# A change to a kernel

A Trainium2 kernel in raw Bass. Each change is traced through the code before it is run; then its result is given, and at the end why.

## The inputs

From the reference program:

~~~python
D_MODEL = 1024
BATCH = 1
SEQ = 512
DEPTH = 2
N_ATTN_HEADS = 4
QK_NOPE_DIM = 128
QK_ROPE_DIM = 64
QK_HEAD_DIM = QK_NOPE_DIM + QK_ROPE_DIM
V_HEAD_DIM = 128
Q_RANK = 256
KV_RANK = 128
ATTN_WIDTH = N_ATTN_HEADS * V_HEAD_DIM
ROPE_THETA = 10000.0
Q_BLOCK = 128
CONV_CH = 512
CONV_WIDTH = 31
CONV_PAD = CONV_WIDTH // 2
D_MIX = ATTN_WIDTH + CONV_CH
IN_WIDTH = Q_RANK + KV_RANK + QK_ROPE_DIM + 2 * CONV_CH
N_EXPERTS = 16
CAPACITY_FACTOR = 2
EXPERT_FF = 1024
N_MOD = 6
EPS = 1e-6
DEPTH_2 = 1
N_MEM = 256
CHUNK = 128
A_GROUPS = 8
A_WIDTH = 1024
A_GROUP_DIM = A_WIDTH // A_GROUPS
B_HEADS = 10
B_WIDTH = 1280
B_HEAD_DIM = B_WIDTH // B_HEADS
CONV_WIDTH_2 = 4
LRU_C = 8.0
C_HEADS = 4
C_HEAD_DIM = 256
C_WIDTH = C_HEADS * C_HEAD_DIM
N_BRANCH = 3
IN_WIDTH_2 = 2 * A_WIDTH + 2 * B_WIDTH + C_WIDTH + N_BRANCH * D_MODEL
SPLIT_POINTS = (A_WIDTH, 2 * A_WIDTH, 2 * A_WIDTH + B_WIDTH, 2 * A_WIDTH + 2 * B_WIDTH,
                2 * A_WIDTH + 2 * B_WIDTH + C_WIDTH)
def setup_inputs(seed=0):
    out = dict(first_inputs(seed))
    for name, value in second_inputs(seed + 1).items():
        if name != "x":
            out[name + "_2"] = value
    return out
def setup_inputs(seed=0):
    import zlib
    import numpy as np
    out = dict(_drawn_inputs(seed))
    spreads = {}
    factors = {'q_latent_g': 8.0,
     'kv_latent_g': 3.834,
     'q_head_g': 7.658,
     'k_head_g': 7.41,
     'conv_b': 5.205,
     'conv_norm_b': 8.0}
    for name, (base, spread) in spreads.items():
        noise = np.random.default_rng([zlib.crc32(name.encode()), seed]).standard_normal(out[name].shape)
        drawn = base * np.exp(spread * noise) if base else spread * noise
        out[name] = __import__('jax').numpy.asarray(drawn.astype(out[name].dtype))
    for name, factor in factors.items():
        out[name] = (out[name] * factor).astype(out[name].dtype)
    return out
~~~

## The kernel

This version passes the check below. Parts that the changes do not touch are left out, as marked.

~~~python
import math
from contextlib import ExitStack
import concourse.bass as bass
from concourse import mybir
F32 = mybir.dt.float32
I32 = mybir.dt.int32
ALU = mybir.AluOpType
ACT = mybir.ActivationFunctionType
AX_X = mybir.AxisListType.X
P = 128
D = 1024
KT = D // P
S = 512
TT = S // P
# ... lines 15 to 19 left out
CONV_CH, TAPS = 512, 31
CT = CONV_CH // P
PAD = TAPS // 2
YW = S + 2 * PAD
EXPERTS, CAP = 16, 64
PAIRS = EXPERTS // 2
# ... lines 26 to 31 left out
HALF = 512
# ... lines 33 to 99 left out
def load_ada(sp, A, M, n, c, ahead):
    w_ada = A["w_ada"][bass.ds(n, 1)].rearrange("a (k p) n -> p (a k) n", p=P)
    sp.dma_start(ada_place(M, c), w_ada[:, :, HALF * c:HALF * (c + 1)]).then_inc(ahead["ada"][c], 16)
def load_input(sp, A, M, n, landed):
    w = A["w_in"][bass.ds(n, 1)].rearrange("a (k p) n -> p (a k) n", p=P)
    for i, c0 in enumerate(input_columns()[0:4]):
        sp.dma_start(input_weights(M["ring"], i), w[:, :, c0:c0 + P]).then_inc(landed[i // 2], 16)
# ... lines 107 to 130 left out
def prologue(nc, A, sem, M):
    ahead = dict(tables=sem("tables_out"), rows=sem("ahead_rows"), ada=[sem(f"ada_in{i}") for i in range(4)],
                 slot_in=[sem(f"slot_in{i}") for i in range(SLOTS)], rows_in2=sem("rows_in2"), rows2=M["scr"][:, 3, 0:2 * P], chunk=[first_mixer_chunk(M, i) for i in range(SLOTS)], mem=tuple(memory_halves(M)), halves=first_halves(M))
    ps, const, xT = M["ps"], M["const"], M["xT"]
    ident = const[:, C_IDENT:C_IDENT + P]
    x_tok, scr = M["ring"][:, 0:TT * D].rearrange("p (t d) -> p t d", t=TT), M["scr"]
# ... lines 137 to 143 left out
        sem(n) for n in ("x_turned", "c_turned", "x_kept", "c_act", "ones_set"))
    angle_ready, p_step, p_act, p_sq = sem("angle_ready"), sem("p_step"), sem("p_act"), sem("p_sq")
    sq = M["hy"][:, KT * S:2 * KT * S].rearrange("p (k n) -> p k n", k=KT)
    with nc.Block() as block:
# ... lines 148 to 156 left out
        def _(pe):
            pe.wait_ge(const_in, 16)
            pe.wait_ge(c_in, 16)
            pe.transpose(ps[:, 7, 0:KT], c_rows[0:KT, :], ident[0:KT, 0:KT]).then_inc(c_turned, 1)
# ... lines 161 to 220 left out
def layer(nc, A, sem, M, l, ahead):
    ps, const, xT, ring, scr = M["ps"], M["const"], M["xT"], M["ring"], M["scr"]
    ident, rot = const[:, C_IDENT:C_IDENT + P], const[:, C_ROT:C_ROT + P]
# ... lines 224 to 228 left out
    hy, h_tok, one_hot_T = M["hy"], M["h_tok"], M["one_hot_T"]
# ... lines 230 to 234 left out
    CHUNK = TT * D
    ada = [ada_place(M, i) for i in ADA_PLACES]
    ada_row = [one_hot_T[:, CHUNK + i * P:CHUNK + (i + 1) * P] for i in range(4)]
    c_rep = one_hot_T[:, CHUNK + 4 * P:CHUNK + 4 * P + KT * GROUP].rearrange("p (k n) -> p k n", k=KT)
    w_in_high = [M["one_hot_T_r"][:, i * KT * P:(i + 1) * KT * P].rearrange("p (k n) -> p k n", k=KT) for i in range(3)]
# ... lines 240 to 244 left out
    w_in, w_in_low = ([input_weights(M[n], i) for i in range(IN_TILES)] for n in ("ring", "ring_r"))
    w_out = ring[:, 3 * CHUNK:5 * CHUNK].rearrange("p (k n) -> p k n", k=KT)
    w_out_low = M["ring2_r"][:, 0:2 * CHUNK].rearrange("p (k n) -> p k n", k=KT)
    w_out_high = [M[n][:, a:a + CHUNK].rearrange("p (k n) -> p k n", k=4)[:, k, :] for n, a in (("ring2_r", 2 * CHUNK), ("one_hot_T_r", 0)) for k in range(4)]
    mix_low, mix_high = h_low, h_high
    MIX_ORDER = (0, 1, 2, 4, 5, 6, 7, 3)
# ... lines 251 to 257 stand in the diff
    qn, qr, kn, kr = cut(ring, 0, 4), cut(ring, 4, 2), cut(ring, 6, 4), cut(ring, 10, 2)
    V, PT, prob = cut(ring, 12, 4), cut(ring, 16, 4), cut(ring, 20, 3)
    ypad = h_tok[:, 0:CT * YW].rearrange("p (c n) -> p c n", c=CT)
    w_r = h_tok[:, CT * YW:CT * YW + KT * GROUP].rearrange("p (k n) -> p k n", k=KT)
    cq = h_tok[:, 2560:2560 + 1024].rearrange("p (k n) -> p k n", k=2)
    ckv = h_tok[:, 3584:4096]
    sqs, acc, sig, krg = cut(one_hot_T, 0, 11), cut(one_hot_T, 11, 4), one_hot_T[:, 15 * HALF:16 * HALF], M["krg"]
    h_tok3 = h_tok[:].rearrange("p (t d) -> p t d", t=TT)
    ohT = M["hy_r"][:, 2 * D:2 * D + 2 * S].rearrange("p (e n) -> p e n", e=2)
    ye_hi, ye_lo = (M["one_hot_T_r"][:, EXPERTS * S // 2 + i * D:EXPERTS * S // 2 + (i + 1) * D] for i in range(2))
    ROT_BANKS, V_BANKS = (4, 5, 0), (5, 0, 1, 5)
    x_sq = hy[:, KT * S:2 * KT * S].rearrange("p (k n) -> p k n", k=KT)
    SCATTER_BANKS, LAST_BANKS = (0, 5, 6, 7, 0, 5, 6, 7), (1, 2, 0, 3, 5, 0, 3, 5)
    GATHER_BANKS = (0, 5)
    stat = M["stat"]
    mx, nmx, rsum, rrs, rqs, rqk = (stat[:, a:b] for a, b in ((0, 16), (16, 32), (32, 48), (48, 64), (64, 80), (80, 112)))
    root, head_rms, kd = M["krg"][:, 0:P], rin[:, 2, :], rin[:, 3, :]
    root2 = scr[:, 3, 0:2 * P]
    rowsA, rowsB = vector_rows(M)
    mem_tok = one_hot_T[:, EXPERTS * S - MT * D:EXPERTS * S].rearrange("p (t d) -> p t d", t=MT)
    memT = hy[:, KT * S + KT * MEM:KT * S + 2 * KT * MEM].rearrange("p (k m) -> p k m", k=KT)
# ... lines 279 to 281 left out
    lg, aff, top8, rankT = (M[n] for n in ("lg", "aff", "top8", "rankT"))
    work, affT, rank = (hy[0:EXPERTS, i * S:(i + 1) * S] for i in range(3))
    lgT = scr[:, 0, 0:2 * P]
    w_rs = h_tok[:, 2560:2560 + KT * GROUP].rearrange("p (k n) -> p k n", k=KT)
    x_rms, x_inv = nmx[:, 0:TT], nmx[:, TT:2 * TT]
    rbias = M["rbias"]
# ... lines 288 to 298 stand in the diff
    uq_in, w_out_in, w_r_in = sem("uq_in"), sem("w_out_in"), sem("w_r_in")
    w_in_first, w_in_split, w_in_ready, h_split, h_low_ready, w_out_split, w_out_ready, mix_split, mix_ready = (
        sem(n) for n in ("w_in_first", "w_in_split", "w_in_ready", "h_split", "h_low_ready", "w_out_split", "w_out_ready", "mix_split", "mix_ready"))
    n_sq, n_ss, n_root, n_inv, n_bc, n_xn, h_ready = (sem(n) for n in ("n_sq", "n_ss", "n_root", "n_inv", "n_bc", "n_xn", "h_ready"))
# ... lines 303 to 305 left out
        sem(n) for n in ("qk_mm", "qk_ev", "rot_mm", "roped", "head_ss", "head_root", "head_cols", "kd_ready", "kb_mm", "qk_ready"))
    s_done, nm_ready, exp_done, inv_ready, prob_ready, t_done, pt_ev, pv_done, pv_ev = (
        sem(n) for n in ("s_done", "nm_ready", "exp_done", "inv_ready", "prob_ready", "t_done", "pt_ev", "pv_done", "pv_ev"))
# ... lines 309 to 321 stand in the diff
        sem(n) for n in ("mem_in", "mem_step", "mem_var", "mem_root", "mem_norm", "mem_mm", "mem_vec", "memT_ready", "memT_split", "kv_split"))
    kv_high, kv_low = first_halves(M)
    def expert_chunk(e, j):
        if isinstance(e, int) and e == 0:
# ... lines 326 to 332 stand in the diff
    with nc.Block() as block:
        @block.sync
        def _(sp):
            w_ada = at("w_ada").rearrange("a (k p) n -> p (a k) n", p=P)
            w = at("w_in").rearrange("a (k p) n -> p (a k) n", p=P)
            def ada_chunk(c):
                before = max(b for b in range(c) if ADA_PLACES[b] == ADA_PLACES[c])
                sp.wait_ge(ada_used, before + 1)
                sp.dma_start(ada[c], w_ada[:, :, HALF * c:HALF * (c + 1)]).then_inc(ada_in[ADA_PLACES[c]], 16)
            load_input(sp, A, M, l, w_in_in)
            ada_chunk(4)
            for piece, then in ((2, (5,)), (CT, (6,)), (3, range(7, 12))):
# ... lines 345 to 347 left out
                else:
                    sp.wait_ge(ahead["tables"], 16)
                    sp.dma_start(ring[:, CHUNK:CHUNK + KT * first].rearrange("p (k n) -> p k n", k=KT), w[:, :, 0:first]).then_inc(w_in_in[piece], 16)
# ... lines 351 to 355 left out
            sp.dma_start(ring[:, TABLES:TABLES + 2 * S], A["rope"]).then_inc(uq_in, 16)
# ... lines 357 to 360 left out
            def load(e, j):
                name, k = ("w_gate", "w_up", "w_down")[j // 2], 4 * (j % 2)
                w = A[name][bass.ds(l, 1), bass.ds(e, 1)].rearrange("a e (k p) n -> p (a e k) n", p=P)
                place, landed, _ = expert_chunk(e, j)
                sp.dma_start(place, w[:, k:k + 4]).then_inc(landed, 16)
            sp.wait_ge(pv_done, HEADS)
            for j in (1, 2, 3):
                load(0, j)
# ... lines 369 to 375 stand in the diff
                load(1 + (n + EARLY) // 6, (n + EARLY) % 6)
            with sp.If(l < DEPTH - 1):
                load_rows(sp, A, M, (l + 1) % DEPTH, ahead)
            with sp.If(l > DEPTH - 2):
                sp.wait_ge(chunk_used, 8)
# ... lines 381 to 383 left out
            def shifted(e, j):
                sp.wait_ge(chunk_used, 6 * e + (j - 5))
                load(e, j)
            for j in range(EARLY, 6):
                shifted(2, j)
            with sp.Fori(3, EXPERTS) as e:
                for j in range(6):
                    shifted(e, j)
# ... lines 392 to 400 stand in the diff
                load_mixer(sp, A, M, ahead)
        @block.gpsimd
        def _(pool):
            pool.wait_ge(w_in_in[0], 32)
            for i in range(2):
                pool.tensor_copy(w_in_high[i], w_in[i]).then_inc(w_in_first, 1)
            pool.wait_ge(ada_used, 4)
# ... lines 408 to 417 stand in the diff
                for kt in range(KT):
                    pool.wait_ge(memT_split, kt + 1)
                    pool.tensor_tensor(memT_low[:, kt, :], memT[:, kt, :], memT_high[:, kt, :].bitcast(F32), ALU.subtract)
        @block.tensor
        def _(pe):
# ... lines 423 to 426 left out
            def broadcast(bank, x):
                for g in range(TT):
                    first = ident[:, GROUP * g:GROUP * g + 1].to_broadcast([P, P])
                    mm = pe.matmul(ps[:, bank, g * P:(g + 1) * P], first, x, start=True, stop=True)
                return mm
            def sum_and_route(kt):
                pe.wait_ge(n_sq, kt + 1)
                grouped_sum(0, 0, scr[:, kt % 4, :], kt == 0, kt == KT - 1).then_inc(n_ss, 1)
# ... lines 435 to 439 left out
                mm.then_inc(r_mm, 1)
            pe.wait_ge(ahead["rows"], 16 * 13 * (l + 1))
            pe.transpose(ps[:, 5, 0:NVEC], rowsA[0:NVEC, :], ident[0:NVEC, 0:NVEC]).then_inc(rowsT_done, 1)
            pe.transpose(ps[:, 7, 0:TAPS * CT], rowsB[0:TAPS * CT, :], ident[0:TAPS * CT, 0:TAPS * CT]).then_inc(rowsT_done, 1)
# ... lines 444 to 450 left out
            def ada_turn(c, bank):
                pe.wait_ge(ada_rows, c + 1)
                pe.transpose(ps[:, bank, (c % 4) * P:(c % 4 + 1) * P], ada_row[c % 4], ident).then_inc(ada_cols, 1)
# ... lines 454 to 463 left out
            for at_tile, i in enumerate(IN_ORDER):
# ... lines 465 to 497 left out
                if at_tile == 9:
                    pe.wait_ge(ada_rows, 12)
                    for k in range(3):
                        pe.wait_ge(lat_sq, k + 1)
                        grouped_sum(6, P * (k // 2), scr[:, k, :], k != 1, k != 0).then_inc(lat_ss, 1)
# ... lines 503 to 507 left out
            def rotate(i, bank):
                pe.matmul(ps[:, bank, :], rot, krg[:] if i == 0 else qr[:, i - 1, :], start=True, stop=True).then_inc(rot_mm, 1)
# ... lines 510 to 591 left out
            for i in range(4 * HEADS + 3):
# ... lines 593 to 635 left out
                if i == 13:
                    pe.wait_ge(cinv, 1)
                    broadcast(7, scr[:, 0, 0:P]).then_inc(cbc, 1)
# ... lines 639 to 651 left out
            pe.wait_ge(rT_kept, 2)
            for n in range(2):
                turn = pe.transpose(ps[:, 1, n * P:(n + 1) * P], lgT[:, n * P:(n + 1) * P], ident)
            turn.then_inc(r_done, 1)
            def turn_rows(i):
                t, g = i // 2, i % 2
                if i >= 4:
                    pe.wait_ge(htok_ev, i - 3)
                for b in range(4):
                    kt = 4 * g + b
                    mm = pe.transpose(ps[:, 2 + i % 4, b * P:(b + 1) * P], xT[:, kt, t * P:(t + 1) * P], ident)
                mm.then_inc(htok_mm, 1)
            for i in range(4):
                turn_rows(i)
            pe.wait_ge(aff_ready, 1)
            for t in range(TT):
                mm = pe.transpose(ps[0:EXPERTS, 6, t * P:(t + 1) * P], aff[:, t, :], ident)
            mm.then_inc(affT_done, 1)
            for i in range(4, 2 * TT):
                turn_rows(i)
            pe.wait_ge(rank_ready, 1)
            for t in range(TT):
# ... lines 674 to 699 stand in the diff
                one_hot = ohT[:, bass.ds(n % 2, 1), :].rearrange("p a n -> p (a n)")
                for dt in tiles:
                    tile, bank = slice(dt * P, (dt + 1) * P), banks[dt]
                    if dt >= again:
# ... lines 704 to 710 left out
            def expert(n, r, first, last):
                e = 2 * n + r
                for j in range(4):
                    if r == 0 and j < 2:
                        pe.wait_ge(xe_ready, 2 * n + (j + 1))
# ... lines 716 to 722 left out
                    mm.then_inc(chunk_used, 1)
                if r == 0 and not first:
                    pe.wait_ge(st_free, n + 2)
# ... lines 726 to 728 left out
                if r == 1 and not last:
                    gather(n + 1)
                pe.wait_ge(hid_ready, e + 1)
                for b in range(4):
                    mm = pe.transpose(ps[:, 3, b * P:(b + 1) * P], hid[:, b * P:(b + 1) * P], ident)
                mm.then_inc(hidT_mm, 1)
                if r == 0 and not first:
# ... lines 736 to 742 stand in the diff
                    weights, landed, count = expert_chunk(e, j)
                    pe.wait_ge(landed, count)
                    for k in range(4):
                        at_f = k * P + CAP * (j - 4)
                        for half in range(2):
                            mm = pe.matmul(ps[CAP * half:CAP * (half + 1), 4, :], hidT[:, at_f:at_f + CAP],
                                           weights[:, k, half * HALF:(half + 1) * HALF], start=(j == 4 and k == 0), stop=(j == 5 and k == 3))
# ... lines 750 to 756 stand in the diff
                expert(n, 0, False, False)
                expert(n, 1, False, False)
            expert(PAIRS - 1, 0, False, True)
            expert(PAIRS - 1, 1, False, True)
            def turn_memory(kt):
                bank, col = MEM_AT[kt]
                for t in range(MT):
                    mm = pe.transpose(ps[:, bank, col + t * P:col + (t + 1) * P], mem_tok[:, t, kt * P:(kt + 1) * P], ident)
                return mm
            with pe.If(l > DEPTH - 2):
                pe.wait_ge(mem_norm, MT)
                pe.wait_ge(st_free, PAIRS + 1)
                turn_memory(0)
                pe.transpose(ps[:, 6, MEM:MEM + 2 * KT], rowsA[0:2 * KT, :], ident[0:2 * KT, 0:2 * KT]).then_inc(mem_mm, 1)
# ... lines 771 to 773 left out
            with pe.If(l > DEPTH - 2):
# ... lines 775 to 780 left out
                pe.wait_ge(x2_ready, KT * (PAIRS - 1) + 1)
                turn_memory(7).then_inc(mem_mm, 1)
                for dt in range(KT):
                    pe.wait_ge(x2_ready, KT * (PAIRS - 1) + (dt + 1))
# ... lines 785 to 790 left out
        def _(act):
            act.activation(root, ps[:, SQ_SUM, 0:P], ACT.Sqrt, bias=eps, scale=1.0 / D).then_inc(n_root, 1)
            def ada_kept(c, bank):
# ... lines 794 to 796 left out
                act.activation(ada_row[c % 4], ps[:, bank, 0:P], ACT.Copy).then_inc(ada_rows, 1)
            def w_in_split_tile(at_tile):
# ... lines 799 to 803 left out
                if i < IN_TILES - 1:
                    act.activation(high, w_in[i], ACT.Copy).then_inc(w_in_split, 1)
                else:
                    act.activation(high.rearrange("p k (a n) -> p k a n", a=2),
                                   w_in[i].unsqueeze(2).to_broadcast([P, KT, 2, ROPE]), ACT.Copy).then_inc(w_in_split, 1)
# ... lines 809 to 811 left out
            for kt in range(KT):
                act.wait_ge(n_xn, kt + 1)
                act.activation(hT[:, kt, :], hT[:, kt, :], ACT.Identity, bias=mod[:, SHIFT1 + kt:SHIFT1 + kt + 1],
                               scale=smod[:, kt:kt + 1]).then_inc(h_ready, 1)
                act.wait_ge(h_ready, kt + 1)
                act.activation(h_high[:, kt, :], hT[:, kt, :], ACT.Copy).then_inc(h_split, 1)
            w_in_split_tile(2)
            for at_tile, i in enumerate(IN_ORDER):
# ... lines 820 to 827 left out
                if 2 * CT <= i < 11:
                    n = i - 2 * CT
                    act.activation(scr[:, n, :], ps[:, bank, :], ACT.Square).then_inc(lat_sq, 1)
                    act.activation(cq[:, n, :] if n < 2 else ckv, ps[:, bank, :], ACT.Copy).then_inc(act_proj, 1)
                if i == 11:
                    act.activation(sqs[:, 10, :], ps[:, bank, :], ACT.Square)
                    act.activation(krg[:], ps[:, bank, :], ACT.Identity, scale=vec[:, KRG:KRG + 1]).then_inc(act_proj, 1)
                if at_tile + 3 < IN_TILES:
                    w_in_split_tile(at_tile + 3)
                if at_tile == 9:
                    for n, width in enumerate((Q_RANK, KV_RANK)):
                        act.wait_ge(lat_ss, 3)
                        act.activation(root2[:, n * P:(n + 1) * P], ps[:, 6, n * P:(n + 1) * P], ACT.Sqrt, bias=eps, scale=1.0 / width).then_inc(lat_root, 1)
            for i in range(10):
                act.wait_ge(qk_mm, i + 1)
                src = ps[:, i % 6, :]
                if i < 6 and i % 3 < 2:
                    h = 2 * (i // 3) + i % 3
                    act.activation(sqs[:, h, :], src, ACT.Square)
                    act.activation(qn[:, h, :], src, ACT.Identity, scale=vec[:, QHG:QHG + 1]).then_inc(qk_ev, 1)
                elif i < 6:
                    act.activation(sqs[:, 4 + i // 3, :], src, ACT.Square)
                    act.activation(qr[:, i // 3, :], src, ACT.Identity, scale=vec[:, QRG:QRG + 1]).then_inc(qk_ev, 1)
                else:
                    act.activation(sqs[:, i, :], src, ACT.Square)
                    act.activation(kn[:, i - 6, :], src, ACT.Identity, scale=vec[:, KHG:KHG + 1]).then_inc(qk_ev, 1)
            act.activation(scr[:, 3, 1:2], eps, ACT.Sqrt)
            act.wait_ge(head_ss, 1)
            act.activation(head_rms, ps[:, 6, :], ACT.Sqrt, bias=eps, scale=1.0 / QK).then_inc(head_root, 1)
            for t, bank in enumerate(V_BANKS):
                act.wait_ge(qk_mm, 10 + t + 1)
                act.activation(V[:, t, :], ps[:, bank, :], ACT.Copy).then_inc(qk_ev, 1)
            act.activation(scr[:, 3, 0:1], eps, ACT.Exp)
            for i in range(4 * HEADS + 4):
# ... lines 862 to 867 left out
                if 1 <= i <= 4 * HEADS:
                    act.wait_ge(inv_ready, i)
                    act.activation(prob[:, (i - 1) % 3, :], prob[:, (i - 1) % 3, :], ACT.Copy, scale=rrs[:, i - 1:i]).then_inc(prob_ready, 1)
                j = i - 2
                if 0 <= j < 4 * HEADS:
# ... lines 873 to 875 left out
                    act.activation(PT[:, :, (j % TT) * P:(j % TT + 1) * P], ps[:, 3 + j % 2, :].rearrange("p (c n) -> p c n", c=TT), ACT.Copy).then_inc(pt_ev, 1)
                if i in (8, 9):
                    for c in (2 * (i - 8), 2 * (i - 8) + 1):
                        act.wait_ge(cdev, c + 1)
                        act.activation(scr[:, c, :], acc[:, c, :], ACT.Square).then_inc(csq, 1)
                if i == 11:
                    act.wait_ge(cvar, 1)
                    act.activation(scr[:, 0, 0:P], ps[:, 7, 0:P], ACT.Sqrt, bias=eps, scale=1.0 / CONV_CH).then_inc(croot, 1)
                if 3 <= i < 3 + KT:
# ... lines 885 to 887 left out
                    act.activation(w_out_high[kt], w_out[:, kt, :], ACT.Copy).then_inc(w_out_split, 1)
                if i == 4 * HEADS + 1:
                    for c in range(CT):
                        act.wait_ge(cnorm, c + 1)
                        act.activation(mix[:, HEADS + c, :], acc[:, c, :], ACT.Silu, bias=vec[:, CNB + c:CNB + c + 1], scale=vec[:, CNG + c:CNG + c + 1]).then_inc(cmix, 1)
                        act.wait_ge(cmix, c + 1)
                        act.activation(mix_high[:, HEADS + c, :], mix[:, HEADS + c, :], ACT.Copy).then_inc(mix_split, 1)
                if i >= 7 and i % TT == 3:
                    h = (i - 7) // TT
                    act.wait_ge(pv_done, h + 1)
                    act.activation(mix_high[:, h, :], ps[:, 5, :], ACT.Copy).then_inc(mix_split, 1)
                    act.activation(mix[:, h, :], ps[:, 5, :], ACT.Copy).then_inc(pv_ev, 1)
            act.activation(root[:, 0:1], eps, ACT.Sqrt)
            for kt in range(KT):
# ... lines 902 to 904 left out
                act.activation(scr[:, kt % 4, :], xT[:, kt, :], ACT.Square).then_inc(n_sq, 1)
            act.wait_ge(r_done, 1)
            act.activation(x_rms, ps[:, 1, P:2 * P].rearrange("p (t n) -> p t n", t=TT)[:, :, 0], ACT.Sqrt, bias=eps, scale=1.0 / D).then_inc(n_root, 1)
            act.activation(scr[:, 3, 0:1], eps, ACT.Exp)
            act.wait_ge(r_sub, 1)
            act.activation(lg[:], lg[:], ACT.Exp).then_inc(r_exp, 1)
            for i in range(2 * TT):
# ... lines 912 to 930 stand in the diff
                    if r == 0:
                        act.wait_ge(st_free, n + 2)
                        if not first:
                            act.wait_ge(ye_lo_ready, n)
                    out = ye[CAP * r:CAP * (r + 1), :]
                    for half in range(2):
                        rows = slice(CAP * half, CAP * (half + 1))
                        made = act.activation(out[:, half * HALF:(half + 1) * HALF], ps[rows, 4, :], ACT.Identity, scale=gcol[rows, r:r + 1])
# ... lines 939 to 945 stand in the diff
            with act.If(l > DEPTH - 2):
                act.wait_ge(mem_var, MT)
                act.activation(mem_rstd, mem_mv.rearrange("p (t s) -> p t s", s=2)[:, :, 1], ACT.Sqrt, bias=const[:, C_EPS5:C_EPS5 + 1]).then_inc(mem_root, 1)
                act.activation(stat[:, 82:83], eps, ACT.Silu)
            pair_of_experts(PAIRS - 1, False, True)
            with act.If(l < DEPTH - 1):
                for dt in range(KT):
                    act.wait_ge(x2_ready, KT * (PAIRS - 1) + (dt + 1))
                    act.activation(x_sq[:, dt, :], xT[:, dt, :], ACT.Square).then_inc(t_sq, 1)
            with act.If(l > DEPTH - 2):
                act.wait_ge(ahead["slot_in"][0], 16)
                act.activation(kv_high, h_tok[:, 0:SLOT], ACT.Copy).then_inc(kv_split, 1)
                act.wait_ge(mem_mm, 1)
                act.activation(const[:, C_MG:C_MG + 2 * KT], ps[:, 6, MEM:MEM + 2 * KT], ACT.Copy).then_inc(mem_vec, 1)
                act.wait_ge(mem_vec, 1)
                for kt in range(KT):
                    bank, col = MEM_AT[kt]
                    act.wait_ge(mem_mm, (kt + 1) // 2 + 1)
                    act.activation(memT[:, kt, :], ps[:, bank, col:col + MEM], ACT.Identity, bias=mem_bias[:, kt:kt + 1], scale=mem_gain[:, kt:kt + 1]).then_inc(memT_ready, 1)
                    act.wait_ge(memT_ready, kt + 1)
                    act.activation(memT_high[:, kt, :], memT[:, kt, :], ACT.Copy).then_inc(memT_split, 1)
        @block.vector
        def _(dve):
# ... lines 969 to 987 left out
            def convolve():
                last = [0] * CT
                for n, (c, t) in enumerate(tap_order()):
# ... lines 991 to 994 left out
                    else:
                        dve.wait_ge(conv_tap, last[c])
# ... lines 997 to 1000 left out
            def w_in_rest(at_tile):
# ... lines 1002 to 1007 left out
                if i < IN_TILES - 1:
                    dve.tensor_tensor(w_in_low[i], w_in[i], high, ALU.subtract).then_inc(w_in_ready, 1)
                else:
                    dve.wait_ge(proj, IN_ORDER.index(2 * CT) + 1)
                    dve.tensor_tensor(w_in_low[2 * CT].rearrange("p k (a n) -> p k a n", a=2), w_in[i].unsqueeze(2).to_broadcast([P, KT, 2, ROPE]),
                                      high.rearrange("p k (a n) -> p k a n", a=2), ALU.subtract).then_inc(w_in_ready, 1)
            for i in range(2):
                w_in_rest(i)
            for kt in range(KT):
                dve.wait_ge(h_split, kt + 1)
                dve.tensor_tensor(h_low[:, kt, :], hT[:, kt, :], h_high[:, kt, :].bitcast(F32), ALU.subtract).then_inc(h_low_ready, 1)
# ... lines 1019 to 1069 left out
            def key_norm(h):
# ... lines 1071 to 1073 left out
                dve.tensor_tensor(kr[half, h // 2, :], krg[half, :], ps[half, 6, :], ALU.mult).then_inc(qk_ready, 1)
# ... lines 1075 to 1077 left out
            def mix_rest(n):
# ... lines 1079 to 1082 left out
                dve.tensor_tensor(mix_low[:, kt, :], mix[:, kt, :], mix_high[:, kt, :].bitcast(F32), ALU.subtract).then_inc(mix_ready, 1)
            for i in range(4 * HEADS + 1):
# ... lines 1085 to 1105 left out
                if 7 <= i < 7 + KT:
                    kt = i - 7
                    dve.wait_ge(w_out_split, kt + 1)
                    dve.tensor_tensor(w_out_low[:, kt, :], w_out[:, kt, :], w_out_high[kt].bitcast(F32), ALU.subtract).then_inc(w_out_ready, 1)
# ... lines 1110 to 1115 left out
                if i == 12:
                    dve.wait_ge(croot, 1)
                    dve.reciprocal(scr[:, 0, 0:P], scr[:, 0, 0:P]).then_inc(cinv, 1)
# ... lines 1119 to 1128 left out
            dve.wait_ge(r_mm, KT)
            dve.tensor_copy(lgT[:, P:2 * P], ps[:, 0, 0:P]).then_inc(rT_kept, 1)
            dve.tensor_copy(lgT[:, 0:P], ps[:, 1, 0:P]).then_inc(rT_kept, 1)
# ... lines 1132 to 1141 left out
            dve.tensor_tensor(lg[:], lg[:], mx[:, 0:TT].unsqueeze(2).to_broadcast([P, TT, EXPERTS]), ALU.subtract).then_inc(r_sub, 1)
            dve.wait_ge(r_exp, 1)
# ... lines 1144 to 1147 left out
            dve.tensor_tensor(aff[:], lg[:], rrs[:, 0:TT].unsqueeze(2).to_broadcast([P, TT, EXPERTS]), ALU.mult).then_inc(aff_ready, 1)
            dve.wait_ge(affT_done, 1)
# ... lines 1150 to 1160 left out
            dve.tensor_tensor(rankm, rank, affT, ALU.mult).then_inc(rank_ready, 1)
            dve.wait_ge(rankT_done, 1)
            turned = ps[:, 7, 0:TT * EXPERTS].rearrange("p (t e) -> p t e", t=TT)
            def build(n, ranks):
                dve.tensor_tensor(s_pair.rearrange("p t (r s) -> p t r s", r=2), slot_row.rearrange("p (r s) -> p r s", r=2).unsqueeze(1).to_broadcast([P, TT, 2, CAP]),
                                  ranks[:, :, bass.ds(2 * n, 2)].unsqueeze(3).to_broadcast([P, TT, 2, CAP]), ALU.is_equal).then_inc(s_built, 1)
# ... lines 1167 to 1173 left out
            def tokens(n):
                for half in range(2):
                    dve.wait_ge(xeT_mm, 2 * n + (half + 1))
                    dve.tensor_tensor(x_parts[half], x_turned[half], x_scale[half], ALU.mult).then_inc(xe_scaled, 1)
                    dve.wait_ge(xe_scaled, 2 * n + (half + 1))
                    dve.tensor_tensor(x_parts[half], x_parts[half], x_shift[half], ALU.add).then_inc(xe_ready, 1)
            def outputs_rest(n):
                dve.wait_ge(ye_hi_ready, n + 1)
                dve.tensor_tensor(ye_lo, ye, ye_hi.bitcast(F32), ALU.subtract).then_inc(ye_lo_ready, 1)
# ... lines 1183 to 1186 left out
            def hidden(n, r):
                dve.wait_ge(sg_ready, 2 * n + (r + 1))
                dve.wait_ge(chunk_used, 12 * n + (6 * r + 4))
                dve.tensor_tensor(hid, sg, ps[:, 2, :], ALU.mult).then_inc(hid_ready, 1)
            def pair_of_experts(n, first, last):
                if not first:
                    outputs_rest(n - 1)
                dve.wait_ge(st_mm, n + 1)
                dve.wait_ge(ye_free, 2 * n + 1)
# ... lines 1196 to 1198 left out
                dve.tensor_scalar(ohT[:, bass.ds(n % 2, 1), :].rearrange("p a n -> p (a n)"), ps[:, 6, :], slot_col, None, ALU.is_equal).then_inc(st_free, 1)
# ... lines 1200 to 1210 left out
            dve.memset(gcol[:], 0.0).then_inc(st_free, 1)
# ... lines 1212 to 1215 left out
            with dve.If(l > DEPTH - 2):
# ... lines 1217 to 1227 left out
                for t in range(MT):
                    dve.tensor_scalar(mem_tok[:, t], mem_tok[:, t], mem_mv[:, 2 * t:2 * t + 1], mem_rstd[:, t:t + 1], ALU.subtract, ALU.mult).then_inc(mem_norm, 1)
            pair_of_experts(PAIRS - 1, False, True)
            outputs_rest(PAIRS - 1)
            add_pair(PAIRS - 1, LAST_BANKS)
def memory(nc, ctx):
    M = dict(ps=ctx.enter_context(nc.psum_tensor("ps", [P, 8, 512], F32)))
    with nc.sbuf_tensor("xT_r", [P, KT, S], FR) as rounded:
        M["xT_r"] = rounded
    for name, shape in dict(xT=[P, KT, S], const=[P, C_ALL], ones=[P, P]).items():
        M[name] = ctx.enter_context(nc.sbuf_tensor(name, shape, F32))
    return M
def memory1(nc, ctx, M):
# ... lines 1241 to 1247 stand in the diff
        **shared, scr=[P, 4, S],
        krg=[P, S], c_col=[P, KT], vec=[P, NVEC], convw=[P, TAPS * CT],
        mod=[P, N_MOD * KT], smod=[P, 2 * KT], stat=[P, 112],
        lg=[P, TT, EXPERTS], aff=[P, TT, EXPERTS], rankT=[P, TT, EXPERTS], top8=[EXPERTS, 8],
        gcol=[P, 2], rbias=[P, EXPERTS],
    ).items():
        M[name] = ctx.enter_context(nc.sbuf_tensor(name, shape, F32))
# ... lines 1255 to 1259 left out
B_W, B_HEADS, TAPS_B = 1280, 10, 4
# ... lines 1261 to 1276 left out
def second(nc, A, sem, M, ahead_of):
    ps, const, xT, ones = M["ps"], M["const"], M["xT"], M["ones"]
    ident = const[:, C_IDENT:C_IDENT + P]
# ... lines 1280 to 1312 left out
        sem(n) for n in ("rows_turned", "vec2_ready", "bc_in", "wab_in", "ws_in", "kv_out", "kv_back"))
    mean_kept, mean_bc = sem("mean_kept"), sem("mean_bc")
    w_split, w_ready, x_split, x_ready, u_split, u_low_ready, ob_split, ob_low_ready, y_split, y_low_ready, x_whole = (
        sem(n) for n in ("w_split", "w_ready", "x_split", "x_ready", "u_split", "u_low_ready", "ob_split", "ob_low_ready", "y_split", "y_low_ready", "x_whole"))
# ... lines 1317 to 1319 left out
        sem(n) for n in ("bz_mm", "bz_ev", "xc_ready", "bg_mm", "bg_ev", "at_ready", "m2_ready", "mult_ready", "ob_ready", "lru_ready", "pads_zero"))
# ... lines 1321 to 1323 left out
        sem(n) for n in ("v_mm", "v_biased", "v_gelu", "v_var", "v_root", "v_ready", "u_mm", "u_ready", "sp_mm", "oa_ready"))
# ... lines 1325 to 1327 left out
        sem(n) for n in ("cs_done", "cnm_ready", "cexp_done", "cdiag_ready", "ct_done", "cpt_ev", "cpv_done", "oc_ready"))
# ... lines 1329 to 1394 left out
    with nc.Block() as block:
# ... lines 1396 to 1419 left out
        def _(pool):
# ... lines 1421 to 1423 left out
            def low(i, dst, src, high):
                pool.wait_ge(w_split, i)
                pool.tensor_tensor(dst, src, high.bitcast(F32), ALU.subtract).then_inc(w_ready, 1)
# ... lines 1427 to 1431 left out
            for dst, src in ((bv_row, A["b_in_2"][:, Z_V:Z_V + A_W]), (lvg_row, A["ln_v_g_2"]), (lvb_row, A["ln_v_b_2"]),
                             (bs_row, A["b_s_2"].rearrange("a g t -> a (g t)"))):
                pool.dma_start(dst, src.to_broadcast([P, D])).then_inc(bc_in, 16)
# ... lines 1435 to 1440 left out
        def _(pe):
# ... lines 1442 to 1457 left out
            def turn_vectors():
                pe.wait_ge(rows_in2, 16 * 15)
                pe.transpose(ps[:, 6, 0:NV1], rows1[0:NV1, :], ident[0:NV1, 0:NV1]).then_inc(rows_turned, 1)
                pe.transpose(ps[:, 7, 0:NV2 - NV1], rows2[0:NV2 - NV1, :], ident[0:NV2 - NV1, 0:NV2 - NV1]).then_inc(rows_turned, 1)
# ... lines 1462 to 1660 left out
        def _(act):
# ... lines 1662 to 1665 left out
            def ahead(i):
                while split[0] <= min(i + AHEAD, CH_E - 1):
                    n = split[0]
                    act.wait_ge(slot_in[n % SLOTS], landed(n))
                    act.activation(slot_of(w_high, n), landed_chunk(n), ACT.Copy).then_inc(w_split, 1)
                    split[0] += 1
            def kv_kept(i):
# ... lines 1673 to 1679 left out
                act.activation(out, ps[:, bank, 0:2 * P], ACT.Copy).then_inc(kv_ready, 1)
# ... lines 1681 to 1690 left out
            act.activation(tmp[:, 4, 0:P], ps[:, 1, 0:P], ACT.Sqrt, bias=eps, scale=1.0 / D).then_inc(l_root, 1)
# ... lines 1692 to 1808 left out
            for i in range(N + 4):
# ... lines 1810 to 1827 left out
                if i >= 7 and i % TT == 3:
                    h = (i - 7) // TT
                    act.wait_ge(cpv_done, h + 1)
                    for d in range(2):
                        act.activation(u[:, 2 * h + d, :], ps[:, 5 + d, :], ACT.Copy)
                        last = act.activation(act_high[:, 2 * h + d, :], ps[:, 5 + d, :], ACT.Copy)
# ... lines 1834 to 1854 left out
        def _(dve):
# ... lines 1856 to 1969 left out
            for h in range(B_HEADS):
                last = h == B_HEADS - 1
# ... lines 1972 to 1988 left out
                if h in V_SLOTS:
# ... lines 1990 to 1993 left out
                    cs = slice(n * 2 * P, (n + 1) * 2 * P)
# ... lines 1995 to 2097 left out
def sparse(nc, A, sem, M):
    ps, const, xT, ones = M["ps"], M["const"], M["xT"], M["ones"]
    ident = const[:, C_IDENT:C_IDENT + P]
# ... lines 2101 to 2132 left out
        sem(n) for n in ("group_ready", "count_mm", "tg_ready", "disp_ready", "disp_mm", "idx_ready", "dest_ready"))
    row_mm, row_kept, rows_out, hot0_ready = sem("row_mm"), sem("row_kept"), sem("rows_out"), sem("hot0_ready")
    slot_in = [sem(f"ring3_in{i}") for i in range(RING)]
    chunk_used, w_split, w_ready = sem("chunk_used3"), sem("w_split3"), sem("w_ready3")
    xg_in = [sem(f"xg_in{i}") for i in range(2)]
    xt_mm, xh_ready, xl_ready = sem("xt_mm"), sem("xh_ready"), sem("xl_ready")
    sg_ready, hid_ready, hidT_mm, hidT_ready, hidT_low, y_kept = (
        sem(n) for n in ("sg_ready3", "hid_ready3", "hidT_mm3", "hidT_ready3", "hidT_low3", "y_kept"))
# ... lines 2141 to 2151 left out
    with nc.Block() as block:
# ... lines 2153 to 2207 left out
        def _(pe):
# ... lines 2209 to 2260 left out
            def turn_tokens(i):
                pe.wait_ge(xg_in[i % 2], 16 * (i // 2 + 1))
                pe.wait_ge(xl_ready, 2 * i)
                for half in range(2):
                    for b in range(4):
                        kt = 4 * half + b
                        mm = pe.transpose(ps[:, 6 + half, b * P:(b + 1) * P], xg[i % 2][:, kt * P:(kt + 1) * P], ident)
                    mm.then_inc(xt_mm, 1)
# ... lines 2269 to 2290 left out
            def down(n):
# ... lines 2292 to 2295 left out
                if is_split("down", n):
# ... lines 2297 to 2299 left out
                    for k in range(2):
                        for half in range(2):
                            out, cs = ps[:, 2 + half, :], slice(half * HALF, (half + 1) * HALF)
# ... lines 2303 to 2390 left out
        def _(dve):
# ... lines 2392 to 2425 left out
            ng, tiles, tend, toff, slot, tidx, pos = (V[n] for n in ("ng", "tiles", "tend", "toff", "slot", "tidx", "pos"))
# ... lines 2427 to 2474 left out
            def keep_y(i):
# ... lines 2476 to 2479 left out
                for half in range(2):
                    cs = slice(half * HALF, (half + 1) * HALF)
# ... lines 2482 to 2527 left out
    M = dict(M)
# ... lines 2529 to 2533 left out
        M[name] = ctx.enter_context(nc.sbuf_tensor(name, shape, F32))
    for name, shape in dict(ring3_high=[P, RING * SLOT], xg_high=[P, 2, KT, P], xg_low=[P, 2, KT, P], hidT_high=[P, 2, 2, P], hidT_low=[P, 2, 2, P]).items():
        M[name] = ctx.enter_context(nc.sbuf_tensor(name, shape, FR))
    for name, shape in dict(xtok=[P, TT, D], route=[P, sum(ROUTE.values())], w_r2=[P, KT, GROUP], xg=[P, 2, D], yt=[P, 2, D], sg3=[P, 2, FF2],
                            hid3=[P, 2, FF2], hidT=[P, 2, 2, P], rows3=[P, 2 * D]).items():
        M[name] = ctx.enter_context(nc.sbuf_tensor(name, shape, F32))
# ... lines 2540 to 2542 left out
    M = dict(M)
# ... lines 2544 to 2548 left out
        M[name] = ctx.enter_context(nc.sbuf_tensor(name, shape, F32))
    for name, shape in dict(w_high=[P, SLOTS * SLOT], x_high=[P, KT, S], act_high=[P, KT, S]).items():
        M[name] = ctx.enter_context(nc.sbuf_tensor(name, shape, FR))
    for name, shape in dict(lru=[P, 6, B_HEADS], small=[P, 112], vec2=[P, NV2]).items():
        M[name] = ctx.enter_context(nc.sbuf_tensor(name, shape, F32))
# ... lines 2554 to 2556 left out
        M = memory(nc, ctx)
# ... lines 2558 to 2586 left out
    half = ROPE // 2
# ... lines 2588 to 2614 left out
~~~

## The check

Each version is built for the chip and then run in the instruction-level simulator with its race detector on. The run must end, and the outputs must be finite and agree with the reference within bounds. A version can fail by a data race, a semaphore race, a deadlock, NaN or inf, wrong values, a read of memory that it has not written, or a refusal by the build. The simulator fills memory that was never written with NaN and refuses most reads of bytes that still belong to an earlier tile.

## Change 1, to the kernel above

~~~diff
--- before.py
+++ after.py
@@ -251,7 +251,7 @@
     w_uq = ring[:, 5 * CHUNK:5 * CHUNK + 2 * HEADS * QK].rearrange("p (k n) -> p k n", k=2)
     w_ukv = ring[:, 5 * CHUNK + 2 * HEADS * QK:5 * CHUNK + 2 * HEADS * QK + HEADS * (NOPE + VD)]
     chunk = [ring[:, i * CHUNK:(i + 1) * CHUNK].rearrange("p (k n) -> p k n", k=4) for i in range(6)]
-    early = [x[:, a:a + CHUNK].rearrange("p (k n) -> p k n", k=4) for x, a in ((hy, CHUNK), (one_hot_T, CHUNK))]
+    early = [x[:, a:a + CHUNK].rearrange("p (k n) -> p k n", k=4) for x, a in ((hy, CHUNK), (one_hot_T, CHUNK), (one_hot_T, 0))]
     EARLY = len(early)
     def cut(region, at, n):
         return region[:, at * HALF:(at + n) * HALF].rearrange("p (k n) -> p k n", k=n)
@@ -288,11 +288,8 @@
     rankm, gcol = M["krg_r"][0:EXPERTS, :], M["gcol"]
     sel_pair = M["hy_r"][0:EXPERTS, 7 * S - P:7 * S]
     x_e, sg, hid = (scr[:, 0, :], hy[:, 7 * S:8 * S]), scr[:, 1, :], scr[:, 2, :]
-    x_rows = hy[:, D:2 * D]
     hidT = sg
-    s_pair = M["scr_r"][:, 3, :].rearrange("p (t n) -> p t n", t=TT)
-    h_high3 = M["one_hot_T_r"][:, 0:CHUNK].rearrange("p (t d) -> p t d", t=TT)
-    h_low3 = M["h_tok_r"][:].rearrange("p (t d) -> p t d", t=TT)
+    s_pair = scr[:, 3, :].rearrange("p (t n) -> p t n", t=TT)
     rowsT_done, vec_ready, ada_in = sem("rowsT_done"), sem("vec_ready"), ahead["ada"]
     c_spread, ada_used, ada_rows, ada_cols, mod_ready = (sem(n) for n in ("c_spread", "ada_used", "ada_rows", "ada_cols", "mod_ready"))
     w_in_in = {piece: sem(f"w_in_in{piece}") for piece in range(CT + 1)}
@@ -309,13 +306,13 @@
     conv_tap, cmean, cdev, csq, cvar, croot, cinv, cbc, cnorm, cmix = (
         sem(n) for n in ("conv_tap", "cmean", "cdev", "csq", "cvar", "croot", "cinv", "cbc", "cnorm", "cmix"))
     wout_done, x1_ready = sem("wout_done"), sem("x1_ready")
-    r_mm, rT_kept, r_done, r_sub, r_exp, aff_ready, affT_done, htok_mm, htok_ev, htok_low, rank_ready, rankT_done = (
-        sem(n) for n in ("r_mm", "rT_kept", "r_done", "r_sub", "r_exp", "aff_ready", "affT_done", "htok_mm", "htok_ev", "htok_low", "rank_ready", "rankT_done"))
+    r_mm, rT_kept, r_done, r_sub, r_exp, aff_ready, affT_done, htok_mm, htok_ev, rank_ready, rankT_done = (
+        sem(n) for n in ("r_mm", "rT_kept", "r_done", "r_sub", "r_exp", "aff_ready", "affT_done", "htok_mm", "htok_ev", "rank_ready", "rankT_done"))
     r_bias_mm, r_bias_kept, r_scaled, xe_scaled, sel_built = (sem(n) for n in ("r_bias_mm", "r_bias_kept", "r_scaled", "xe_scaled", "sel_built"))
     chunk_in, early_in = [sem(f"chunk_in{i}") for i in range(6)], [sem(f"early_in{i}") for i in range(EARLY)]
-    xe_kept, xeT_mm = sem("xe_kept"), sem("xeT_mm")
-    chunk_used, s_built, xe_mm, xe_ready, st_mm, st_free, sg_ready, hid_ready, hidT_mm, hidT_ready, ye_free = (
-        sem(n) for n in ("chunk_used", "s_built", "xe_mm", "xe_ready", "st_mm", "st_free", "sg_ready", "hid_ready", "hidT_mm", "hidT_ready", "ye_free"))
+    xeT_mm = sem("xeT_mm")
+    chunk_used, s_built, xe_ready, st_mm, st_free, sg_ready, hid_ready, hidT_mm, hidT_ready, ye_free = (
+        sem(n) for n in ("chunk_used", "s_built", "xe_ready", "st_mm", "st_free", "sg_ready", "hid_ready", "hidT_mm", "hidT_ready", "ye_free"))
     ye_hi_ready, ye_lo_ready, out_done, x2_ready = (sem(n) for n in ("ye_hi_ready", "ye_lo_ready", "out_done", "x2_ready"))
     d_step, t_sq = sem("d_step"), sem("t_sq")
     mem_in, mem_step, mem_var, mem_root, mem_norm, mem_mm, mem_vec, memT_ready, memT_split, kv_split = (
@@ -326,7 +323,7 @@
             return chunk[(j - 1) % 6], chunk_in[(j - 1) % 6], 16
         if isinstance(e, int) and e == 1 and j < EARLY:
             return early[j], early_in[j], 16
-        slot = (j - 3) % 6
+        slot = (j - 1 - EARLY) % 6
         return chunk[slot], chunk_in[slot], 16 * e if j < EARLY else 16 * e + 16
     def at(name):
         return A[name][bass.ds(l, 1)]
@@ -369,7 +366,7 @@
             sp.wait_ge(cmix, CT)
             load(1, 1)
             sp.wait_ge(wout_done, KT)
-            for e, j in ((0, 0), (0, 4), (0, 5), (1, 0)):
+            for e, j in ((0, 0), (0, 4), (0, 5), (1, 0), (1, 2)):
                 load(e, j)
             for n in range(6):
                 sp.wait_ge(chunk_used, n + 1)
@@ -392,9 +389,9 @@
             with sp.If(l < DEPTH - 1):
                 after, used = (l + 1) % DEPTH, 6 * EXPERTS
                 for c in range(3):
-                    sp.wait_ge(chunk_used, used - (5 - c))
+                    sp.wait_ge(chunk_used, used - (4 - c))
                     load_ada(sp, A, M, after, c, ahead)
-                sp.wait_ge(xe_mm, 2 * PAIRS)
+                sp.wait_ge(xeT_mm, 2 * PAIRS)
                 load_ada(sp, A, M, after, 3, ahead)
             with sp.If(l > DEPTH - 2):
                 sp.wait_ge(st_mm, PAIRS)
@@ -408,10 +405,6 @@
             pool.memset(w_r[:, :, EXPERTS:GROUP], 0.0)
             pool.memset(ypad[:, :, 0:PAD], 0.0)
             pool.memset(ypad[:, :, PAD + S:YW], 0.0).then_inc(pad_zero, 1)
-            for i in range(2 * TT):
-                pool.wait_ge(htok_ev, i + 1)
-                cs = slice((i % 2) * HALF, (i % 2 + 1) * HALF)
-                pool.tensor_tensor(h_low3[:, i // 2, cs], h_tok3[:, i // 2, cs], h_high3[:, i // 2, cs].bitcast(F32), ALU.subtract).then_inc(htok_low, 1)
             with pool.If(l > DEPTH - 2):
                 pool.wait_ge(kv_split, 1)
                 pool.tensor_tensor(kv_low, h_tok[:, 0:SLOT], kv_high.bitcast(F32), ALU.subtract)
@@ -674,26 +667,18 @@
                 mm = pe.transpose(ps[:, 7, t * EXPERTS:(t + 1) * EXPERTS], rankm[:, t * P:(t + 1) * P].bitcast(F32), ident[0:EXPERTS, 0:EXPERTS])
             mm.then_inc(rankT_done, 1)
             pe.wait_ge(htok_ev, 2 * TT)
-            pe.wait_ge(htok_low, 2 * TT)
             def gather(n):
                 pe.wait_ge(s_built, n + 1)
                 for half in range(2):
-                    cs = slice(half * HALF, (half + 1) * HALF)
-                    for t in range(TT):
-                        pe.matmul(ps[:, GATHER_BANKS[half], :], s_pair[:, t, :], h_high3[:, t, cs], start=(t == 0), stop=False)
-                        mm = pe.matmul(ps[:, GATHER_BANKS[half], :], s_pair[:, t, :], h_low3[:, t, cs], start=False, stop=(t == TT - 1))
-                    mm.then_inc(xe_mm, 1)
-            def turn_tokens(n):
-                for half in range(2):
-                    pe.wait_ge(xe_kept, 2 * n + (half + 1))
                     for b in range(4):
                         kt = 4 * half + b
-                        mm = pe.transpose(ps[:, GATHER_BANKS[half], b * P:(b + 1) * P], x_rows[:, kt * P:(kt + 1) * P], ident)
+                        for t in range(TT):
+                            mm = pe.matmul(ps[:, GATHER_BANKS[half], b * P:(b + 1) * P], h_tok3[:, t, kt * P:(kt + 1) * P], s_pair[:, t, :], start=(t == 0), stop=(t == TT - 1))
                     mm.then_inc(xeT_mm, 1)
             def gates(n):
                 pe.wait_ge(st_free, n + 1)
                 for t in range(TT):
-                    pe.matmul(ps[:, 7, 0:2], s_pair[:, t, :].bitcast(F32), aff[:, t, bass.ds(2 * n, 2)], start=(t == 0), stop=(t == TT - 1))
+                    pe.matmul(ps[:, 7, 0:2], s_pair[:, t, :], aff[:, t, bass.ds(2 * n, 2)], start=(t == 0), stop=(t == TT - 1))
                 pe.wait_ge(sel_built, n + 1)
                 pe.matmul(ps[:, 6, :], sel_pair, rankm, start=True, stop=True).then_inc(st_mm, 1)
             def scatter(n, tiles, banks, again):
@@ -736,7 +721,6 @@
                     scatter(n - 1, range(6, KT), SCATTER_BANKS, 4)
                 if r == 1 and not last:
                     gates(n + 1)
-                    turn_tokens(n + 1)
                 pe.wait_ge(hidT_ready, e + 1)
                 pe.wait_ge(ye_free, e + 1)
                 for j in range(4, 6):
@@ -750,7 +734,6 @@
                     mm.then_inc(chunk_used, 1)
             gather(0)
             gates(0)
-            turn_tokens(0)
             expert(0, 0, True, False)
             expert(0, 1, True, False)
             with pe.Fori(1, PAIRS - 1) as n:
@@ -912,19 +895,12 @@
                 act.wait_ge(htok_mm, i + 1)
                 act.wait_ge(n_inv, 2)
                 cs, factor = slice((i % 2) * HALF, (i % 2 + 1) * HALF), x_inv[:, i // 2:i // 2 + 1]
-                act.activation(h_tok3[:, i // 2, cs], ps[:, 2 + i % 4, :], ACT.Copy, scale=factor)
-                act.activation(h_high3[:, i // 2, cs], ps[:, 2 + i % 4, :], ACT.Copy, scale=factor).then_inc(htok_ev, 1)
+                act.activation(h_tok3[:, i // 2, cs], ps[:, 2 + i % 4, :], ACT.Copy, scale=factor).then_inc(htok_ev, 1)
             act.activation(stat[:, 0:1], stat[:, 0:1], ACT.Copy).then_inc(ye_free, 1)
-            def gathered(n):
-                for half in range(2):
-                    act.wait_ge(xe_mm, 2 * n + (half + 1))
-                    act.activation(x_rows[:, half * HALF:(half + 1) * HALF], ps[:, GATHER_BANKS[half], :], ACT.Copy).then_inc(xe_kept, 1)
             def pair_of_experts(n, first, last):
                 for r in range(2):
                     act.wait_ge(chunk_used, 12 * n + (6 * r + 2))
                     act.activation(sg, ps[:, 1, :], ACT.Silu).then_inc(sg_ready, 1)
-                    if r == 1 and not last:
-                        gathered(n + 1)
                     act.wait_ge(hidT_mm, 2 * n + (r + 1))
                     act.activation(hidT, ps[:, 3, :], ACT.Copy).then_inc(hidT_ready, 1)
                     act.wait_ge(chunk_used, 12 * n + (6 * r + 6))
@@ -939,7 +915,6 @@
                     made.then_inc(ye_free, 1)
                 act.wait_ge(ye_free, 2 * n + 3)
                 act.activation(ye_hi, ye, ACT.Copy).then_inc(ye_hi_ready, 1)
-            gathered(0)
             pair_of_experts(0, True, False)
             with act.Fori(1, PAIRS - 1) as n:
                 pair_of_experts(n, False, False)
@@ -1241,7 +1216,7 @@
     M = dict(M)
     shared = dict(hy=[P, 2 * KT * S], h_tok=[P, TT * D], one_hot_T=[P, EXPERTS * S], ring=[P, 6 * TT * D])
     with ExitStack() as rounded:
-        halves = dict(ring=[P, 3 * TT * D], ring2=[P, 3 * TT * D], scr=[P, 4, S], krg=[P, S])
+        halves = dict(ring=[P, 3 * TT * D], ring2=[P, 3 * TT * D], krg=[P, S])
         for name, shape in {**shared, **halves}.items():
             M[name + "_r"] = rounded.enter_context(nc.sbuf_tensor(name + "_r", shape, FR))
     for name, shape in dict(
~~~

### Trace

1. Hunks in order.
- `early` gains one_hot_T[:, 0:4096], so EARLY becomes 3.
- x_rows, h_high3 and h_low3 go; `s_pair` becomes an F32 slice of `scr[:, 3, :]`.
- Semaphores htok_low, xe_kept and xe_mm go.
- The slot formula becomes `(j - 1 - EARLY) % 6`.
- SP also loads (1, 2) after wout_done.
- Next-layer ada loads wait one chunk later; the fourth waits on xeT_mm.
- Pool's low-half loop goes.
- PE's gather writes transposed tokens directly into banks 0 and 5; turn_tokens goes.
- ACT loses the h_high3 copy and gathered().
- `halves` loses `scr=[P, 4, S]`.

2. Does the chunk rotation still match? Expert 0 holds j=1..5 in slots 0..4 and j=0 in slot 5. For n=0, slot 5 is freed by use 1 and (1,3) maps to (3-4)%6=5. For n=1, (1,4) goes to slot 0. For n=2, (1,5) goes to slot 1. For n=3..5, (2,0), (2,1) and (2,2) go to slots 2, 3, 4, each just freed. The counts agree: (1,3) waits 32, (2,0) waits 16*2=32, and (2,3) waits 48.

3. Does `shifted` free the right use? (2,3) waits 12+3-5=10. The previous holder of slot 5 is (1,3), use 6+4=10. A middle case, (3,0), waits 13, and (2,0) is use 13. The last, (15,5), waits 90, and (14,5) is use 90. The formula closes them.

4. Is early[2] free when loaded? one_hot_T[0:4096] held the second half of w_out_high, read by PE until wout_done, and SP waits `wout_done, KT` first. sqs in the same columns is older work. ye_hi starts at column 4096, above it. The h_high3 writes that used to follow are gone. No printed later writer collides.

5. Are the ada waits right? Formerly uses 91, 92, 93 freed slots 3, 4, 5 (j=0,1,2 under (j-3)%6). Now slots 3, 4, 5 hold j=1,2,3, uses 92, 93, 94, and `used - (4 - c)` gives 92, 93, 94. The fourth load waits xeT_mm 16: two increments for each of 8 gathers, the last reads of h_tok3. The count is reachable.

6. Is the new gather legal and of the right shape? Operand one is h_tok3[:, t, 128 columns], operand two s_pair[:, t, :], both F32, contracting 128 tokens. The output [d, slot] fills 128 columns of a bank, four blocks per bank, the layout the transposes gave. Each block finishes its four matmuls before the next `start`; by the PSUM page of the Trainium skill, first_mm clears bits and not data, so finished blocks survive. gates also has both operands F32. x_turned is defined in lines left out, but the layout in the banks is the same.

7. Are removed waits still balanced? htok_low, xe_kept and xe_mm lose both producers and consumers. PE still waits `htok_ev, 2 * TT`, which now has one increment per ACT copy, 8 in all. That closes h_tok3.

8. What does dropping scr from `halves` do? The rounded tensors are allocated inside an ExitStack that ends before the F32 ones are allocated, so each `_r` name aliases its partner only by position. The old rounded order was hy, h_tok, one_hot_T, ring (3 chunks), ring2 (3 chunks), scr, krg. The F32 order is hy, h_tok, one_hot_T, ring (6 chunks), scr, krg. With X the offset after the ring, scr_r and scr were at X and krg_r and krg at X + 4*512*4 = X + 8192. Now krg_r follows ring2_r and sits at X, exactly over `scr[:, 0, :]` (2048 bytes). The F32 krg stays at X + 8192.

9. Who uses krg_r? `rankm = M["krg_r"][0:EXPERTS, :]`. It is written by `dve.tensor_tensor(rankm, rank, affT, ALU.mult)`, transposed by PE after rank_ready, and read in every pair by `pe.matmul(ps[:, 6, :], sel_pair, rankm, ...)`. Now these bytes are partitions 0..15 of `scr[:, 0, :]`. lgT lies there too, but its PE reads end at r_done, before the aff_ready and affT_done chain that precedes the rankm write. That earlier overlap is ordered.

10. Who writes scr[:, 0, :] afterwards? `x_e = (scr[:, 0, :], hy[:, 7 * S:8 * S])`, 512 columns per half, which is the size of one gather bank. tokens(n) writes `x_parts[half]` twice per half after `xeT_mm` 2n+1. The definition of x_parts is left out; x_e is the only printed buffer of that shape and role, so x_parts[0] is taken to be x_e[0]. rankm must live across all 8 pairs, so it shares bytes with a buffer rewritten every pair.

11. Is the first overwrite ordered against gates(0)? PE issues gather(0), whose half 0 raises xeT_mm to 1, then gates(0) with further waits and the rankm read. DVE tokens(0) needs only xeT_mm>=1 before writing scr[:, 0, :]. Before the change the xeT_mm increment came from turn_tokens, after gates in PE's program order; that ordering is now gone as well. Only `dve.wait_ge(st_mm, n + 1)` could hold tokens back. It stands at the head of pair_of_experts, and the call site of tokens is left out. The line between `dve.memset(gcol[:], 0.0)` and the pair loop has room for one prelude call, and token preparation ahead of the pair is what the PE order calls for: expert(0, 0) needs xe_ready at its start. In that arrangement the DVE write and the PE read of rankm have no order.

12. If tokens(n) instead sits after the st_mm wait, gates(0) reads sound ranks, but expert(0,0) waits xe_ready, so by gates(1) partitions 0..15 hold token values of pair 0. The product sel_pair × rankm is then no rank, the `is_equal` against slot_col finds almost no matches, and pairs 1 to 7 add almost nothing. Those would be finite wrong values, if the simulator did not refuse the read of `krg_r` bytes last written through `scr`.

13. Remaining places: other uses of scr_r would be refused by name, but none is printed. s_pair as plain scr[:, 3, :] is at its old address. Space does not grow, since the rounded tensors are released.

14. Weighing: the rotation, waits and gather hold. The shifted krg_r places rankm on x_e[0], and no placement of tokens saves it. With tokens ahead of the pair, the expected first report is an unordered DVE write against gates' read of rankm; with tokens behind the st_mm wait, gates(1) reads bytes that hold token values and no ranks. The race is met earlier and is the likelier forecast.

Verdict before the run: it fails with a data race (chance of passing: 4 in 100).

### Result

The version failed with a data race.

~~~text
RaceCondition: Single-core race (core 0)
READ(krg_r) without proper synchronization with prior op WRITE(scr) which is DVE instruction #331, but this READ is only synchronized with DVE instructions through #329.
Prior Instruction I-3957 : DVE TensorTensor wait:S[xe_scaled]>=1 out=[dt.float32@scr_set:[[2048, 128], [1, 512]]] in=[dt.float32@scr_set:[[2048, 128], [1, 512]], dt.float32@mod_set+24:[[48, 128], [1, 4], [0, 128]]] op=AluOpType.add  update:S[xe_ready]++1
Current Instruction I-2100 :  PE Matmult wait:S[sel_built]>=1 out=[dt.float32@ps_set+3072:[[4096, 128], [1, 512]]] in=[dt.float32r@krg_r_set:[[512, 16], [1, 512]], dt.float32r@hy_r_set+3456:[[8192, 16], [1, 128]]] start_tensor_calc=True stop_tensor_calc=True tile_size=(32, 128) tile_position=(0, 0)  update:S[st_mm]++1
~~~

## Trying a fix

Steps 8 and 11 found it: DVE #331 (I-3957), the add into `scr`, is unordered with PE's I-2100 read of `krg_r`, which is synchronized only through #329. Dropping `scr` from `halves` moved `rankm`; restoring that spacer separates it from `x_e[0]` without undoing the direct gather.

~~~diff
--- before.py
+++ after.py
@@ -1217,5 +1217,5 @@
     shared = dict(hy=[P, 2 * KT * S], h_tok=[P, TT * D], one_hot_T=[P, EXPERTS * S], ring=[P, 6 * TT * D])
     with ExitStack() as rounded:
-        halves = dict(ring=[P, 3 * TT * D], ring2=[P, 3 * TT * D], krg=[P, S])
+        halves = dict(ring=[P, 3 * TT * D], ring2=[P, 3 * TT * D], scr=[P, 4, S], krg=[P, S])
         for name, shape in {**shared, **halves}.items():
             M[name + "_r"] = rounded.enter_context(nc.sbuf_tensor(name + "_r", shape, FR))
~~~

`krg_r` returns to the bytes of `krg`, 8192 bytes per partition past `scr[:, 0, :]`, so token writes no longer meet `rankm`. The rounded list regains a total that fitted before, and its space is released for the F32 tensors. The remaining risk is a hidden fault in the direct gather or in the earlier load into `one_hot_T[:, 0:4096]`, whose left-out neighbours cannot be read. The printed waits and counts favour a pass. Chance of passing: 90 in 100.

The patched version passed the check.

The patched version passed, which bears out the misplaced `krg_r`; it was not run on a chip. The patch cures the fault: it adds no wait and gives up neither the direct gather nor the third `early` buffer. It takes back one line of the change, the shortened `halves`, and with it no SBUF space, since those tensors are released. No other hunk was tested alone.

## Why change 1 failed

The rule comes from the code: a `_r` buffer matches its F32 partner only by position in the two lists. Before the change the `scr_r` entry, which `s_pair` then used, held `krg_r` on `krg`, clear of the token buffer; moving `s_pair` to `scr` left that entry without a printed use but not without an effect on the layout. A chip would be harmed: engines run in parallel and synchronize only through semaphores (the Trainium skill, architecture page), and the write destroys ranks that later pairs still read, so one more wait would not save them.

The trace in hindsight. Steps 8 to 11 decided it, and they hold. Step 10 took `x_parts[0]` to be `x_e[0]`, and step 11 guessed that `tokens` runs ahead of the `st_mm` wait, both on left-out lines. The message bears out the first with its `scr` operand, and the second by placing the half-0 add before the matmul that raises `st_mm`. Step 12's other branch, token values in place of ranks from pair 1 on, was not run; the patched version lacks it, since `krg_r` no longer lies on `scr[:, 0, :]`. The rotation, ada waits and direct gather of steps 2 to 6 stand in the patched version too.

To carry over. When an entry is added to, removed from or resized in one of two allocation lists that overlay each other by order, recompute the offset of every later entry and check who now reads or writes those bytes.
